# A change to a kernel

A Trainium2 kernel in Tile. Each change is traced through the code before it is run; then its result is given, and at the end why.

## The inputs

From the reference program:

~~~python
D_MODEL = 1024
BATCH = 1
SEQ = 512
DEPTH = 2
CHUNK = 64
N_MEM = 256
N_A_LAYERS = DEPTH // 2
N_B_LAYERS = DEPTH - N_A_LAYERS
MAIN_WIDTH = 3 * D_MODEL // 4
MEM_WIDTH = D_MODEL // 4
MIX_WIDTH = MAIN_WIDTH + MEM_WIDTH
HG_HEAD_DIM = 128
HG_HEADS = MAIN_WIDTH // HG_HEAD_DIM
FOX_HEAD_DIM = 64
FOX_HEADS = MAIN_WIDTH // FOX_HEAD_DIM
MEM_HEADS = 4
MEM_HEAD_DIM = MEM_WIDTH // MEM_HEADS
D_FF = 2816
Q_BLOCK = 128
EPS = 1e-6
A_IN_WIDTH = 4 * MAIN_WIDTH + MEM_WIDTH
B_IN_WIDTH = 2 * MAIN_WIDTH + MEM_WIDTH
KV_WIDTH = 2 * MAIN_WIDTH + FOX_HEADS
GRID_W = 64
N_EVEN = (DEPTH + 1) // 2
N_ODD = DEPTH // 2
DA_HEADS = 4
DA_HEAD_DIM = 64
DA_WIDTH = DA_HEADS * 2 * DA_HEAD_DIM
T5_BUCKETS = 32
T5_MAX_DIST = 128
LRU_WIDTH = D_MODEL // 2
LRU_BLOCKS = 8
LRU_BLOCK = LRU_WIDTH // LRU_BLOCKS
CONV_W = 4
CONV_PAD = (2, 1)
LRU_C = 8.0
EVEN_IN = 4 * DA_WIDTH + 2 * LRU_WIDTH
EVEN_MIX = DA_WIDTH + LRU_WIDTH
NA_HEADS = 16
NA_HEAD_DIM = 64
NA_WIN_R = 8
NA_WIN_C = 16
def setup_inputs(seed=0):
    out = dict(first_inputs(seed))
    for name, value in second_inputs(seed + 1).items():
        if name != "x":
            out[name + "_2"] = value
    return out
def setup_inputs(seed=0):
    import zlib
    import numpy as np
    out = dict(_drawn_inputs(seed))
    spreads = {}
    factors = {'ffn1_norm': 4.46,
     'mix_norm': 3.684,
     'mem_norm': 8.0,
     'mem_q_gain': 8.0,
     'mem_k_gain': 8.0,
     'hgrn_o_gain': 5.535,
     'fox_q_gain': 8.0,
     'kv_norm': 8.0,
     'fox_f_bias': 7.115,
     'fox_k_gain': 8.0,
     'ffn2_norm': 5.402,
     'ada_b_2': 3.726,
     'norm_g_2': 7.919,
     'final_g_2': 8.479,
     't5_table_2': 4.631,
     'da_lam_2': 8.0,
     'da_subln_g_2': 8.0,
     'lru_conv_b_2': 6.0,
     'lru_b_a_2': 28.131,
     'lru_b_x_2': 8.0,
     'na_rpb_2': 8.0}
    for name, (base, spread) in spreads.items():
        noise = np.random.default_rng([zlib.crc32(name.encode()), seed]).standard_normal(out[name].shape)
        drawn = base * np.exp(spread * noise) if base else spread * noise
        out[name] = __import__('jax').numpy.asarray(drawn.astype(out[name].dtype))
    for name, factor in factors.items():
        out[name] = (out[name] * factor).astype(out[name].dtype)
    return out
~~~

## The kernel

This version passes the check below. Parts that the changes do not touch are left out, as marked.

~~~python
import math
from contextlib import ExitStack
import numpy as np
import concourse.bass as bass
import concourse.tile as tile
from concourse import mybir
from concourse._compat import with_exitstack
F32 = mybir.dt.float32
F32R = mybir.dt.float32r
BF16 = mybir.dt.bfloat16
I32 = mybir.dt.int32
AF = mybir.ActivationFunctionType
ALU = mybir.AluOpType
AX = mybir.AxisListType
P = 128
S = 512
D = 1024
KT = D // P
NMEM = 256
# ... lines 20 to 26 stand in the diff
NA_W = 624
NA_TAB = 46 * 15
NA_QB = ((0, 1), (0, 1, 2), (1, 2, 3), (2, 3))
NA_PV = (((1, 0, 3), (0, 0, 2), (2, 1, 3), (3, 2, 3)), ((2, 3, 4), (3, 3, 4)))
T5_LEN = 1024
def param_columns():
    cols, at = {}, 0
    for name, n in (
# ... lines 35 to 44 left out
def pack_params(inputs):
    rows = []
    for name, (_, n) in PCOL.items():
# ... lines 48 to 55 left out
        rows.append(a.reshape(n, P))
# ... lines 57 to 64 left out
def constants():
    p = np.arange(P)
    parts = {"ident": np.eye(P)}
    parts["heads64"] = (p[:, None] // 64 == p[None, :] // 64) / 64.0
    t = np.arange(S)
    parts["chunk"] = np.broadcast_to((t % 64 != 0).astype(float), (P, S))
    masks = []
    for lv in LEVELS:
        t2 = p[p % (2 * lv) >= lv]
        m = (p[:, None] // (2 * lv) == t2[None, :] // (2 * lv)) & (p[:, None] % (2 * lv) < lv)
        masks.append(np.tile(m, (1, 4)))
# ... lines 76 to 89 left out
    at, where = 0, {}
# ... lines 91 to 96 left out
def tile_model(ctx: ExitStack, tc: tile.TileContext, A, out, dbg=None):
    nc = tc.nc
    V, SC, G, TE, DMA = nc.vector, nc.scalar, nc.gpsimd, nc.tensor, nc.sync
    cpool = ctx.enter_context(tc.tile_pool(name="cpool", bufs=1))
    xpool = ctx.enter_context(tc.tile_pool(name="xpool", bufs=1))
    hpool = ctx.enter_context(tc.tile_pool(name="hpool", bufs=8))
    wpool = ctx.enter_context(tc.tile_pool(name="wpool", bufs=3))
    spool = ctx.enter_context(tc.tile_pool(name="spool", bufs=2))
    psum = ctx.enter_context(tc.tile_pool(name="psum", bufs=2, space=bass.MemoryType.PSUM))
    dram = ctx.enter_context(tc.tile_pool(name="dram", bufs=1, space=bass.MemoryType.DRAM))
    class Phase:
        def __init__(self, name, slots):
            self.name, self.slots = name, slots
        def __enter__(self):
            self.cm = tc.tile_pool(name=self.name, bufs=self.slots)
            self.pool = self.cm.__enter__()
            return self
        def __exit__(self, *e):
            return self.cm.__exit__(*e)
        def slot(self, name, dt=F32):
            return self.pool.tile([P, S], dt, tag="slot", name=name)
        def tile(self, shape, name, bufs=1, dt=F32):
            return self.pool.tile(shape, dt, tag=name, name=name, bufs=bufs)
    def bank(tag, name):
        return psum.tile([P, S], F32, tag=tag, name=name)
    def const(dst, key, rows=P, cols=slice(None)):
        at, n = CCOL[key]
        DMA.dma_start(dst, A["const"][0:rows, at:at + n][:, cols])
        return dst
    par = cpool.tile([P, NPAR], F32, name="par")
    DMA.dma_start(par, A["params"])
    def pc(name, i=0, n=1):
        at = PCOL[name][0] + i
        return par[:, at:at + n]
    def filled(shape, value, name):
        t = cpool.tile(shape, F32, name=name)
        G.memset(t, value)
        return t
    ident = cpool.tile([P, P], F32, name="ident")
    heads64 = cpool.tile([P, P], F32, name="heads64")
# ... lines 137 to 142 left out
    def split(dst_hi, dst_lo, src):
        SC.activation(dst_hi, src, AF.Copy)
        V.tensor_tensor(dst_lo, src, dst_hi.bitcast(F32), op=ALU.subtract)
    ahead = [0]
    def load_w(src):
        nk, nc_ = src.shape[1], src.shape[2]
        n = nk * nc_
        raw = wpool.tile([P, 1024], F32, tag="wr", name="wr")
        wh = wpool.tile([P, 1024], F32R, tag="wh", name="wh")
        wl = wpool.tile([P, 1024], F32R, tag="wl", name="wl")
        DMA.dma_start(raw[:, 0:n].rearrange("p (k c) -> p k c", k=nk), src)
# ... lines 154 to 164 stand in the diff
        for j, k in enumerate(ks):
            hi, lo = h[k]
            for i, (a, b) in enumerate(((hi, wh), (hi, wl), (lo, wh))):
                TE.matmul(ps, lhsT=a[:, tcols], rhs=b[:, j, :], start=k == first and i == 0, stop=k == last and i == 2)
    def proj(src, tiles, h, evac, tag="mm", n=S, k0=0, after=None, pre=(), steps=None):
        nk = len(h)
        tiles = list(tiles)
        tags = (tag,) if isinstance(tag, str) else tag
        for at in range(0, len(tiles), 2):
            pair = []
            for m in tiles[at:at + 2]:
# ... lines 176 to 184 stand in the diff
            if at == 0 and after is not None:
                after()
            for i, (m, ps, w) in enumerate(pair):
                evac(at + i, ps[:, 0:n])
    def proj_t(src, chunks, h, evac, blocks, tag="mm"):
        n = src.shape[3]
        per = 1024 // n
        groups = [range(k, min(k + per, KT)) for k in range(0, KT, per)]
        for c in chunks:
            w = [load_w(src[c][:, ks[0]:ks[-1] + 1, :]) for ks in groups]
            for b in range(blocks):
                ps = bank(tag, "ps_projt")
                for wj, ks in zip(w, groups):
                    mm3t(ps[:, 0:n], wj, h, ks, slice(b * P, b * P + P), 0, KT - 1)
                evac(c, b, ps[:, 0:n])
    def rsqrt(dst, src, soon=False):
        rows, n = src.shape
        t = spool.tile([P, S], F32, tag="sqh", name="nwt", bufs=3)[0:rows, 0:n]
        SC.activation(dst, src, AF.Abs_reciprocal_sqrt, bias=eps)
        if soon:
            V.scalar_tensor_tensor(t, src, EPS, dst, op0=ALU.add, op1=ALU.mult)
# ... lines 206 to 209 left out
        V.scalar_tensor_tensor(t, src, EPS, t, op0=ALU.add, op1=ALU.mult)
        V.tensor_scalar(t, t, -0.5, 1.5, op0=ALU.mult, op1=ALU.add)
        V.tensor_tensor(dst, dst, t, op=ALU.mult)
    class Rms:
        def __init__(self, tiles, n, last=False):
            self.n, self.last = n, None
            self.acc = acc = spool.tile([P, S], F32, tag="sqacc", name="sqacc", bufs=1)
            for k, t in enumerate(tiles):
                if last and k == len(tiles) - 1:
                    self.last = spool.tile([P, S], F32, tag="sq", name="sq", bufs=2)
                    SC.activation(self.last[:, 0:n], t, AF.Square)
                elif k == 0:
                    SC.activation(acc[:, 0:n], t, AF.Square)
                else:
                    sq = spool.tile([P, S], F32, tag="sq", name="sq", bufs=2)
                    SC.activation(sq[:, 0:n], t, AF.Square)
                    V.tensor_tensor(acc[:, 0:n], acc[:, 0:n], sq[:, 0:n], op=ALU.add)
        def finish(self, b=None):
            n = self.n
            ps = bank("lg", "ps_stat")
            TE.matmul(ps[:, 0:n], lhsT=all_d, rhs=self.acc[:, 0:n], start=True, stop=self.last is None)
            if self.last is not None:
                TE.matmul(ps[:, 0:n], lhsT=all_d, rhs=self.last[:, 0:n], start=False, stop=True)
            self.b = spool.tile([P, S], F32, tag="rb", name="rb", bufs=1) if b is None else b
            rsqrt(self.b[:, 0:n], ps[:, 0:n], soon=True)
# ... lines 235 to 241 left out
    def h_tile():
        return [hpool.tile([P, S], F32R, tag=t, name=t) for t in ("hi", "lo")]
    def gained(tiles, gain, n=S, new=h_tile):
        res = []
        for k, t in enumerate(tiles):
            hi, lo = new()
# ... lines 248 to 251 left out
    def head_rms(src, n=S, per=2):
        r = spool.tile([P, S], F32, tag="sqh", name="sqh", bufs=3)[:, 0:n]
        SC.activation(r, src, AF.Square)
        ps = bank("acc", "ps_head")[:, 0:n]
        TE.matmul(ps, lhsT=heads64 if per == 2 else heads128, rhs=r, start=True, stop=True)
# ... lines 257 to 259 left out
    for k in range(KT):
        x.append(xpool.tile([P, S], F32, tag=f"x{k}", name=f"x{k}"))
    def dump(name, tiles, n=S):
        if dbg and name in dbg:
            for k, t in enumerate(tiles):
                DMA.dma_start(dbg[name][k * P:k * P + P, 0:n], t)
    def ffn(f, l, side=None, rms=None, pre=None):
        wg, wu, wd = (A[f"{f}_w_{n}"][l] for n in ("gate", "up", "down"))
        with Phase(f"{f}_{l}", 24) as ph:
            h = gained(x, lambda k: pc(f + "_norm", 8 * l + k))
            known = rms is not None
            if not known:
                rms = Rms(x, S)
            for part, (t0, nt) in enumerate(FFN_PARTS):
                hid = []
                for m in range(t0, t0 + nt):
                    w_g, w_u = pre if pre and m == 0 else (load_w(wg[m]), load_w(wu[m]))
                    pg, pu = bank("mm", "ps_g"), bank("pt", "ps_u")
                    for ks in ((range(7), range(7, 8)) if m == 0 else (range(8),)):
                        mm3(pg, w_g, h, ks, 0, 7)
                        mm3(pu, w_u, h, ks, 0, 7)
                    if m == 0 and not known:
                        rms.finish()
                    g = ph.tile([P, S], "fg", bufs=2)
                    u = ph.tile([P, S], "fu", bufs=2)
                    V.tensor_tensor(g, pg, rms.b, op=ALU.mult)
                    SC.activation(g, g, AF.Silu)
                    V.tensor_tensor(u, pu, rms.b, op=ALU.mult)
                    V.tensor_tensor(u, g, u, op=ALU.mult)
                    hi = ph.slot("hid_hi", F32R)
                    lo = ph.slot("hid_lo", F32R)
                    split(hi, lo, u)
                    hid.append((hi, lo))
                def evac(m, ps):
                    V.scalar_tensor_tensor(x[m], ps, 0.5, x[m], op0=ALU.mult, op1=ALU.add)
                proj(wd, range(KT), hid, evac, tag=("acc", "lg"), k0=t0)
                if side is not None:
                    side(ph, part)
    def mixed_tile(src):
        hi, lo = h_tile()
        split(hi, lo, src)
        return hi, lo
    def residual(w, mixed):
        def evac(m, ps):
            V.tensor_tensor(x[m], ps, x[m], op=ALU.add)
        proj(w, range(KT), mixed, evac, tag=("acc", "mm"))
    def mem_kv(ph, l, mt, rms):
        if l == 0:
            for k in range(0, KT, 2):
                t = ph.tile([P, S], "memT", bufs=4)
                DMA.dma_start(t.rearrange("p (j n) -> p j n", j=2),
                              A["memT"][k * P:k * P + 2 * P, :].rearrange("(j p) n -> p j n", p=P))
                mt += [t[:, 0:NMEM], t[:, NMEM:S]]
        mh = gained(mt, lambda k: pc("mem_norm", 8 * l + k), NMEM,
                    lambda: [ph.tile([P, NMEM], "mh_" + t, bufs=8, dt=F32R) for t in ("hi", "lo")])
        if l == 0:
            rms.append(Rms(mt, NMEM))
            rms[0].finish(ph.tile([P, NMEM], "mem_rb"))
            rms[0].finish_col()
        r = rms[0]
        km = cpool.tile([P, 2, NMEM], F32, name=f"km{l}")
        vm = cpool.tile([P, 2, 256], F32, name=f"vm{l}")
        def evac_k(m, ps):
            v = ph.tile([P, NMEM], "km_raw", bufs=2)
            V.tensor_tensor(v, ps, r.b, op=ALU.mult)
            V.scalar_tensor_tensor(km[:, m, :], v, pc("mem_k_gain", l), head_rms(v, NMEM), op0=ALU.mult, op1=ALU.mult)
        def evac_v(c, b, ps):
            SC.activation(vm[:, b, :], ps, AF.Identity, scale=r.col[:, b:b + 1])
        proj(A["w_mem_k"][l], range(2), mh, evac_k, n=NMEM)
        proj_t(A["w_mem_v"][l], range(1), mh, evac_v, 2)
        return km, vm
    qgain = {}
    for name, l in (("mem_q_gain", 0), ("mem_q_gain", 1), ("fox_q_gain", 0)):
        t = cpool.tile([P, 1], F32, name=f"{name}{l}_s")
        V.tensor_scalar(t, pc(name, l), 0.125, None, op0=ALU.mult)
        qgain[name, l] = t
    def mem_queries(new, w, t0, h, rms, l):
        res = []
        def evac(m, ps):
            v = new()
            V.tensor_tensor(v, ps, rms.b, op=ALU.mult)
            V.scalar_tensor_tensor(v, v, qgain["mem_q_gain", l], head_rms(v), op0=ALU.mult, op1=ALU.mult)
            res.append(v)
        proj(w, range(t0, t0 + 2), h, evac)
        return res
    def mem_attention(q, kv, new_k, new_p, new_t):
        km, vm = kv
        keys, po = {}, {}
        def logits(hd):
            i, j = hd // 2, hd % 2
            if j == 0:
                kz = new_k().rearrange("p (j n) -> p j n", j=2)
                G.memset(kz, 0.0)
                for jj in range(2):
                    r = slice(64 * jj, 64 * jj + 64)
                    V.tensor_copy(kz[r, jj, :], km[r, i, :])
# ... lines 356 to 360 left out
            for half in range(2):
                pl = bank("lg", "ps_ml")
                p3 = pl.rearrange("p (b n) -> p b n", b=2)
                for b in range(2):
                    t0 = (2 * half + b) * P
                    TE.matmul(p3[:, b, :], lhsT=q[i][:, t0:t0 + P], rhs=kz[:, j, :], start=True, stop=True)
                V.tensor_reduce(mx[:, 2 * half:2 * half + 2], p3, axis=AX.X, op=ALU.max, negate=True)
                pp = new_p().rearrange("p (j n) -> p j n", j=2)
                for b in range(2):
                    t = 2 * half + b
                    SC.activation(pp[:, b, :], p3[:, b, :], AF.Exp, bias=mx[:, t:t + 1], accum_out=sm[:, t:t + 1])
                rs = sm[:, 2 * half:2 * half + 2]
# ... lines 373 to 405 left out
        for first, second in items:
# ... lines 407 to 412 left out
        SC.activation(t, z, AF.Tanh, scale=0.5)
        V.scalar_tensor_tensor(t, t, 1.0, z, op0=ALU.add, op1=ALU.mult)
# ... lines 415 to 419 left out
        SC.activation(e, e, AF.Exp, scale=-1.0)
        V.tensor_scalar(y, e, 2.0, None, op0=ALU.add)
        V.reciprocal(y, y)
        V.tensor_tensor(y, y, e, op=ALU.mult)
        V.tensor_tensor(y2, y, y, op=ALU.mult)
# ... lines 425 to 428 left out
        V.tensor_tensor(s, s, y, op=ALU.mult)
        V.tensor_scalar(s, s, 2.0, None, op0=ALU.mult)
        return s
    def hgrn_mixer(ph):
# ... lines 433 to 438 left out
        V.tensor_tensor(lb, lg, lg, op=ALU.subtract)
        SC.activation(lb, lb, AF.Exp)
        V.reciprocal(lb1, lb)
        V.tensor_tensor(lb, lb, lb1, op=ALU.mult)
        V.tensor_tensor(lb, lb, lb, op=ALU.subtract)
        V.tensor_scalar(lb1, lb, -1.0, 1.0, op0=ALU.mult, op1=ALU.add)
        h = gained(x, lambda k: pc("mix_norm", k))
        rms = Rms(x, S)
        ahead[0] = 200
        def pair(name, bufs):
            return ph.tile([P, 2, S], name, bufs=bufs)
        def inputs(i):
            z, q, v = pair("hz", 2), pair("hq", 2), ph.tile([P, 4, 256], "hv", bufs=2)
            def scaled(dst, by):
                def evac(m, ps):
# ... lines 454 to 457 left out
            first = i == 0
# ... lines 459 to 464 left out
        def gates(i, z, q, v):
# ... lines 466 to 487 left out
            ends = ph.tile([P, 16], "hends", bufs=2)
# ... lines 489 to 563 left out
        def evac_g(m, ps):
# ... lines 565 to 568 left out
            th = tanhs()
# ... lines 570 to 577 left out
    def shared_kv(ph):
# ... lines 579 to 586 left out
        rms = Rms(x, S)
        def evac_k(m, ps):
# ... lines 589 to 595 left out
        bias = ph.tile([P, 12], "fbias")
# ... lines 597 to 608 left out
        V.tensor_scalar(z, z, 0.0, None, op0=ALU.min)
        V.tensor_tensor(z, z, ls, op=ALU.subtract)
# ... lines 611 to 616 left out
        on = ph.tile([12, S], "fon")
# ... lines 618 to 625 left out
    def fox_mixer(ph):
# ... lines 627 to 646 left out
        rms = Rms(x, S)
        def evac_q(m, ps):
# ... lines 649 to 655 left out
        proj(w, range(6), h, evac_q, tag=("mm", "pt"), after=rms.finish)
# ... lines 657 to 662 left out
        def logits(hd):
# ... lines 664 to 668 left out
            for t in range(4):
# ... lines 670 to 678 left out
                pr.append(p)
            return pr
        def values(hd, pr):
            i, j = hd // 2, hd % 2
            if j == 0:
                po[i] = bank("acc", "ps_fo")
            for s in range(4):
                ptr = bank("pt", "ps_ft")
                for t in range(s, 4):
                    TE.transpose(ptr[:, t * P:t * P + P], pr[t][:, s * P:s * P + P], ident)
                pT = ph.tile([P, S], "fpT", bufs=3)
                (V.tensor_copy if s % 2 else SC.copy)(pT[:, s * P:], ptr[:, s * P:])
                TE.matmul(po[i][64 * j:64 * j + 64, s * P:], lhsT=vt[s][:, hd * 64:hd * 64 + 64], rhs=pT[:, s * P:],
                          start=s == 0, stop=s == 3)
            if j == 1:
                o = ph.slot("fo")
                SC.activation(o, po[i], AF.Copy, scale=0.5)
                outs.append(o)
        qm = mem_queries(tiles_of(ph, "fqm", 2), w, 12, h, rms, 1)
        items = [(lambda hd=hd: logits(hd), lambda was, hd=hd: values(hd, was)) for hd in range(12)]
        mem = mem_attention(qm, kvs[1], *(tiles_of(ph, *t) for t in (("fka", 2), ("fqa", 12), ("fpT", 3))))
        for i in range(6):
            first, second = items[2 * i + 1]
            items[2 * i + 1] = (first, lambda was, second=second, i=i: (second(was), proj(w, [6 + i], h, evac_g)))
# ... lines 703 to 705 left out
        residual(A["w_out"][1], finish_mixed(outs + qm))
    mods = [cpool.tile([P, 24], F32, name=f"mod{l}") for l in range(2)]
    gains = [cpool.tile([P, 8], F32, name=f"gain{l}") for l in range(2)]
    shifted = [cpool.tile([P, 2], F32, name=f"shifted{l}") for l in range(2)]
    sh_scr = dram.tile([2, D], F32, name="sh_scr")
    def modulation(l):
        held = []
        def parts(ph, part):
            if part == 0:
                ca = ph.tile([P, D], f"ca{l}")
                DMA.dma_start(ca, A["c_2"].partition_broadcast(P))
                SC.activation(ca, ca, AF.Silu)
                held.append(ca)
            ca = held[0]
            for i in range(8 * part, 8 * part + 8):
                raw = ph.tile([P, D], "adaw", bufs=3)
                DMA.dma_start(raw, A["ada_w_2"][l, i * P:i * P + P, :])
                V.tensor_tensor_reduce(raw, raw, ca, 1.0, 0.0, ALU.mult, ALU.add, mods[l][:, i:i + 1])
            if part == 2:
                V.tensor_tensor(mods[l], mods[l], pc("ada_b_2", 24 * l, 24), op=ALU.add)
                DMA.dma_start(sh_scr[l].rearrange("(k p) -> p k", p=P), mods[l][:, 0:8])
# ... lines 727 to 733 stand in the diff
        def tokens(t):
            return t if view is None else view(t)
        w = [load_w(src[m]) for m in tiles]
        raw = []
        for k in range(KT):
            hi, lo = h_tile()
            SC.activation(ordered(hi), tokens(x[k]), AF.Copy, scale=gs[:, k:k + 1])
            V.scalar_tensor_tensor(ordered(lo), tokens(x[k]), gs[:, k:k + 1], ordered(hi.bitcast(F32)), op0=ALU.mult,
                                   op1=ALU.subtract)
# ... lines 743 to 767 stand in the diff
            t = ph.tile([P, S], "kz", bufs=4)
            r = slice(64 * j, 64 * j + 64)
            G.memset(t[64 - 64 * j:128 - 64 * j, :], 0.0)
            copy(t[r, :], src[r, :])
            pair.append(t)
        return pair
    nlam, subg = (cpool.tile([P, 1], F32, name=n) for n in ("nlam", "subg"))
    sp_p, sp_n = (cpool.tile([P, 8], F32, name=n) for n in ("sp_p", "sp_n"))
    t5_scr = dram.tile([4, T5_LEN], F32, name="t5_scr")
    def prepare(ph, part):
        if part:
            if part == 1:
                for l in range(2):
                    sh = ph.tile([P, D], "shb", bufs=1)
                    DMA.dma_start(sh, sh_scr[l].partition_broadcast(P))
                    for j in range(2):
                        t = ph.tile([P, D], "shw", bufs=2)
                        DMA.dma_start(t, A["first_w_t"][l, j])
# ... lines 786 to 791 left out
        ps = bank("lg", "ps_lam")
        TE.matmul(ps[:, 0:2], lhsT=ones, rhs=lam2, start=True, stop=True)
        SC.activation(lam2, ps[:, 0:2], AF.Exp)
        lam_init = 0.8 - 0.6 * math.exp(-0.3 * 0)
        V.tensor_tensor(nlam, lam2[:, 1:2], lam2[:, 0:1], op=ALU.subtract)
        V.tensor_scalar(nlam, nlam, lam_init, None, op0=ALU.subtract)
        V.tensor_scalar(subg, pc("da_subln_g_2"), 1.0 - lam_init, None, op0=ALU.mult)
        for j in range(2):
# ... lines 800 to 802 left out
            TE.matmul(ps[0:4, :], lhsT=pc("t5_table_2", 0, 4)[0:32], rhs=hot[0:32, :], start=True, stop=True)
            row = ph.tile([P, S], "t5row", bufs=2)
            SC.copy(row[0:4, :], ps[0:4, :])
            DMA.dma_start(t5_scr[:, j * S:j * S + S], row[0:4, :])
        sp = ph.tile([P, 8], "sp")
        lam = pc("lru_lambda_2", 0, 8)
        ls = log1p_exp_neg_abs(ph, lam, [P, 8])
        V.tensor_scalar(sp, lam, -1.0, 0.0, op0=ALU.mult, op1=ALU.max)
        V.tensor_tensor(sp, sp, ls, op=ALU.add)
        V.tensor_scalar(sp_p, sp, 8.0, None, op0=ALU.mult)
        V.tensor_scalar(sp_n, sp, -8.0, None, op0=ALU.mult)
    def even_mixer(ph):
        w = A["even_w_in_2"]
        mod = mods[0]
        bd = ph.tile([P, 16, P], "bd")
        G.memset(bd, 0.0)
        for ty, src in enumerate((A["lru_w_a_2"], A["lru_w_x_2"])):
            for r in range(2):
                for half in range(2):
# ... lines 822 to 828 stand in the diff
                G.memset(t[64 - 64 * j:128 - 64 * j, :].bitcast(F32), 0.0)
        def evac_x(m, ps, bias=None):
            if bias is None:
                xb = ph.tile([P, S], "xb")
                SC.copy(xb, ps)
            else:
                xb = ps
                V.tensor_scalar(xb, xb, bias, None, op0=ALU.add)
            t = ph.slot("xc")
            V.tensor_scalar(t, xb, pc("lru_conv_w_2", 8 + m), pc("lru_conv_b_2", m), op0=ALU.mult, op1=ALU.add)
            for tap, d in ((0, -2), (1, -1), (3, 1)):
                lo, hi = max(0, -d), S - max(0, d)
# ... lines 841 to 846 stand in the diff
                    pg = bank("pt" if r else "lg", "ps_lru")
                    TE.matmul(pg, lhsT=bd[:, 8 * ty + 4 * r + m, :], rhs=xc[m], start=True, stop=True)
                    ga = ph.slot("lru_g")
# ... lines 850 to 864 stand in the diff
            for m, r in which:
                SC.activation(th[m, r], th[m, r], AF.Sqrt)
            for m, r in which:
                ga, gx = lru[m, r, 0], lru[m, r, 1]
                V.tensor_tensor(gx, gx, th[m, r], op=ALU.mult)
                rev = slice(None, None, -1 if r else None)
                V.tensor_tensor_scan(th[m, r][:, rev], ga[:, rev], gx[:, rev], 0.0, op0=ALU.mult, op1=ALU.add)
            for m in ms:
                V.tensor_tensor(xc[m], th[m, 0], th[m, 1], op=ALU.add)
        qs, ks, vv = [], [], {}
        def evac_q(m, ps):
            hi, lo = (ph.slot("dq", F32R) for _ in range(2))
            SC.activation(hi, ps, AF.Copy, scale=0.125)
            V.scalar_tensor_tensor(lo, ps, 0.125, hi.bitcast(F32), op0=ALU.mult, op1=ALU.subtract)
            qs.append((hi, lo))
        def evac_k(m, ps):
            t = ph.slot("dk")
            SC.copy(t, ps)
            ks.append(t)
        def evac_v(c, b, ps):
# ... lines 885 to 899 stand in the diff
            wr = ph.tile([P, 896], "t5r", bufs=2)
            DMA.dma_start(wr, bass.AP(tensor=t5_scr.tensor, offset=t5_scr.offset + hd * T5_LEN + 1,
                                      ap=[[1, P], [1, 896]]))
            wt = wr[:, ::-1]
            for j in range(2):
                r = slice(64 * j, 64 * j + 64)
                hi, lo = kz[j]
                split(hi[r, :], lo[r, :], ks[hd][r, :])
            at = []
            for t in range(4):
                mx = spool.tile([P, 2], F32, tag="mx", name="mx")
                sm = spool.tile([P, 2], F32, tag="sm", name="sm")
                pm = []
                for j in range(2):
# ... lines 914 to 916 left out
                    for i, (a, b) in enumerate(((qh, kh), (qh, kl), (ql, kh))):
                        TE.matmul(pl, lhsT=a[:, cols], rhs=b, start=i == 0, stop=i == 2)
                    p = ph.tile([P, S], "dp1", bufs=2) if j else ph.slot("dp0")
                    V.tensor_tensor_reduce(p, pl, wt[:, 384 - t * P:896 - t * P], 1.0, -3.0e38, ALU.add, ALU.max,
                                           mx[:, j:j + 1])
                    pm.append(p)
                V.tensor_scalar(mx, mx, -1.0, None, op0=ALU.mult)
                for j in range(2):
                    SC.activation(pm[j], pm[j], AF.Exp, bias=mx[:, j:j + 1], accum_out=sm[:, j:j + 1])
# ... lines 926 to 929 left out
                at.append(pm[0])
            return at
        def values(hd, at):
            po = bank("acc", "ps_do")
            for s in range(4):
                ptr = bank("pt", "ps_dt")
                for t in range(4):
                    TE.transpose(ptr[:, t * P:t * P + P], at[t][:, s * P:s * P + P], ident)
                pT = ph.tile([P, S], "dpT", bufs=2)
                (V.tensor_copy if s % 2 else SC.copy)(pT, ptr)
                TE.matmul(po, lhsT=vv[hd // 2, s // 2][:, s % 2, (hd % 2) * P:(hd % 2) * P + P], rhs=pT, start=s == 0,
                          stop=s == 3)
            o = ph.slot("do")
            SC.copy(o, po)
            outs.append(o)
        def mixed_slots(src):
            hi, lo = ph.slot("mix_hi", F32R), ph.slot("mix_lo", F32R)
            split(hi, lo, src)
            return hi, lo
        mixed, gs = [None] * 8, []
        def evac_gl(m, ps):
# ... lines 951 to 954 left out
            mixed[4 + m] = mixed_slots(o)
        def evac_ga(m, ps):
            gs.append(ph.slot("dga"))
            silu2(gs[-1], ps)
        def second(hd, was):
            values(hd, was)
            if hd < 2:
                proj(w, range(20 + 2 * hd, 22 + 2 * hd), h, lambda m, ps: evac_gl(2 * hd + m, ps))
                return
            if hd == 3:
                for o in outs:
                    V.scalar_tensor_tensor(o, o, subg, head_rms(o, per=1), op0=ALU.mult, op1=ALU.mult)
            proj(w, range(12 + 2 * hd - 4, 14 + 2 * hd - 4), h, evac_ga)
        staggered([(lambda hd=hd: logits(hd), lambda was, hd=hd: second(hd, was)) for hd in range(4)])
        for m in range(4):
            V.scalar_tensor_tensor(outs[m], gs[m], 0.5, outs[m], op0=ALU.mult, op1=ALU.mult)
            mixed[m] = mixed_slots(outs[m])
        def evac(m, ps):
            V.scalar_tensor_tensor(x[m], ps, mod[:, 16 + m:17 + m], x[m], op0=ALU.mult, op1=ALU.add)
        proj(A["even_w_out_2"], range(KT), mixed, evac, tag=("acc", "mm"))
    def view_rows(t):
        return t.rearrange("p (r c) -> p c r", c=64)
    def odd_mixer(ph):
        w = A["odd_w_in_2"]
        mod = mods[1]
        nam = const(ph.tile([P, CCOL["na"][1]], "nam"), "na")
        view = view_rows
        prs = []
        for i in range(2):
            row = []
            for qb, (c0, n) in enumerate(NA_COLS):
                s0, s1 = (c0 * 8) // P, -(-(c0 + n) * 8 // P)
                t = ph.tile([P, (s1 - s0) * P], f"nap{i}_{qb}")
                G.memset(t, 0.0)
                row.append((t, s0, c0 * 8 - s0 * P))
            prs.append(row)
        raws = []
        for i in range(2):
            t = ph.tile([P, 465], f"nraw{i}")
            G.memset(t[:, 0:7], 0.0)
            raws.append(t)
        vv = {}
        def evac_v(c, b, ps):
            if b % 2 == 0:
                vv[c, b // 2] = ph.slot("nv").rearrange("p (b n) -> p b n", b=2)
            SC.copy(vv[c, b // 2][:, b % 2, :], ps)
        def logits(hd, q, kz):
            raw = raws[hd % 2]
            src = A["rpb"]
            DMA.dma_start(raw[:, 7:465], bass.AP(tensor=src.tensor, offset=src.offset + hd * NA_TAB,
                                                 ap=[[15, 16], [1, 8], [1, 458]]))
            near = raw[:, ::-1].rearrange("p (k d) -> p k d", d=15)[:, :, 0:8]
            bias = ph.tile([P, NA_W], "nbias", bufs=2)
            for (at, qb) in zip(NA_OFF, (0, 1, 3)):
                n = NA_COLS[qb][1]
                k0 = 8 if qb == 0 else 0
                b3, m3 = (t[:, at:at + 8 * n].rearrange("p (k d) -> p k d", d=8) for t in (bias, nam))
                G.tensor_tensor(b3, near[:, k0:k0 + n, :], m3, op=ALU.add)
# ... lines 1013 to 1015 left out
            for qb, (c0, n) in enumerate(NA_COLS):
# ... lines 1017 to 1019 left out
                TE.matmul(pl[:, 0:n], lhsT=q[:, qb * P:qb * P + P], rhs=kz[:, c0 * 8:c0 * 8 + n], start=True, stop=True)
                p = t[:, off:off + n]
                at = NA_OFF[(0, 1, 1, 2)[qb]]
                V.tensor_tensor_reduce(p, pl[:, 0:n], bias[:, at:at + n], 1.0, -3.0e38, ALU.add, ALU.max,
                                       mx[:, qb:qb + 1])
                ps_.append(p)
            V.tensor_scalar(mx, mx, -1.0, None, op0=ALU.mult)
            for qb, p in enumerate(ps_):
                SC.activation(p, p, AF.Exp, bias=mx[:, qb:qb + 1], accum_out=sm[:, qb:qb + 1])
            V.reciprocal(sm, sm)
            for qb, p in enumerate(ps_):
                V.tensor_scalar(p, p, sm[:, qb:qb + 1], None, op0=ALU.mult)
        def values(hd, po):
            pT = []
            for s in range(4):
                ptr = bank("pt", "ps_nt")
                qbs = NA_QB[s]
                for qb in qbs:
                    t, s0, _ = prs[hd % 2][qb]
                    TE.transpose(ptr[:, qb * P:qb * P + P], t[:, (s - s0) * P:(s - s0 + 1) * P], ident)
# ... lines 1040 to 1042 left out
                pT.append(d)
            r = slice(64 * (hd % 2), 64 * (hd % 2) + 64)
            for group in NA_PV:
                for g, (s, lo, hi) in enumerate(group):
                    TE.matmul(po[r, lo * P:hi * P],
                              lhsT=vv[hd // 4, s // 2][:, s % 2, (hd % 4) * 64:(hd % 4) * 64 + 64],
                              rhs=pT[s][:, lo * P:hi * P], start=g == 0, stop=g == len(group) - 1)
        outs, po, late = [], {}, []
        qs, kz, gs = {}, {}, {}
        def first_q(m, ps, bias):
            t = ph.tile([P, S], "nq", bufs=3)
            V.tensor_scalar(t, ps, bias, 0.125, op0=ALU.add, op1=ALU.mult)
            qs[m] = t
        def inputs(i2):
            def evac_q(m, ps):
                t = ph.tile([P, S], "nq", bufs=3)
                SC.activation(t, ps, AF.Copy, scale=0.125)
                qs[2 * i2 + m] = t
            def evac_k(m, ps):
# ... lines 1062 to 1068 stand in the diff
                inputs(i // 2)
            logits(hd, qs[i], kz[i][hd % 2])
        def evac_g(i, ps):
            t = ph.tile([P, S], "ng", bufs=2)
            silu2(t, ps)
            V.scalar_tensor_tensor(outs[i], t, 0.5, outs[i], op0=ALU.mult, op1=ALU.mult)
        def second(hd, _):
            i = hd // 2
            if hd % 2 == 0:
                po[i] = bank("acc", "ps_no")
            values(hd, po[i])
            if hd % 2 == 1:
                o = ph.slot("no")
# ... lines 1082 to 1088 stand in the diff
        mixed = []
        for o in outs:
            hi, lo = h_tile()
            split(view_rows(hi), view_rows(lo), o.rearrange("p (c r) -> p c r", r=8))
            mixed.append((hi, lo))
        def evac(m, ps, cols=slice(None)):
            V.scalar_tensor_tensor(x[m][:, cols], ps, mod[:, 16 + m:17 + m], x[m][:, cols], op0=ALU.mult, op1=ALU.add)
        w = A["odd_w_out_2"]
        proj(w, range(KT - 2), mixed, evac, tag=("acc", "mm"))
        pre = [load_w(w[m]) for m in (KT - 2, KT - 1)]
        acc = ph.slot("acc_y")
        for k in range(KT - 2):
            if k == 0:
                SC.activation(acc, x[k], AF.Square)
            else:
                sq = ph.slot("sq_y")
                SC.activation(sq, x[k], AF.Square)
                V.tensor_tensor(acc, acc, sq, op=ALU.add)
        spans = [slice(0, 256), slice(256, 512)]
        rb, last, y = ph.slot("rb_y"), [ph.slot("sq_z") for _ in range(2)], [ph.slot("y") for _ in range(KT)]
        for i, cols in enumerate(spans):
            proj(w, range(KT - 2, KT), [(hi[:, cols], lo[:, cols]) for hi, lo in mixed],
                 lambda m, ps: evac(KT - 2 + m, ps, cols), tag="mm" if i else "acc", n=256, pre=pre)
            ps = bank("lg", "ps_stat")[:, 0:256]
            TE.matmul(ps, lhsT=all_d, rhs=acc[:, cols], start=True, stop=False)
            for m, sq in zip((KT - 2, KT - 1), last):
                SC.activation(sq[:, cols], x[m][:, cols], AF.Square)
                TE.matmul(ps, lhsT=all_d, rhs=sq[:, cols], start=False, stop=m == KT - 1)
            rsqrt(rb[:, cols], ps, soon=True)
        for cols in spans:
            for k in range(KT):
                V.scalar_tensor_tensor(y[k][:, cols], x[k][:, cols], pc("final_g_2", k), rb[:, cols], op0=ALU.mult,
                                       op1=ALU.mult)
                DMA.dma_start(out[k * P:k * P + P, cols], y[k][:, cols])
    mt, mrms, kvs = [], [], []
    def memory(ph, part):
        if part < 2:
            kvs.append(mem_kv(ph, part, mt, mrms))
    def modulations(ph, part):
        for m in mod_parts:
            m(ph, part)
    mod_parts = [modulation(0), modulation(1)]
    pre = [load_w(A["ffn1_w_gate"][0][0])]
    for k in range(KT):
        DMA.dma_start(x[k], A["xT"][k * P:k * P + P, :])
        if k == 1:
            pre.append(load_w(A["ffn1_w_up"][0][0]))
    const(heads64, "heads64")
    const(ident, "ident")
    ffn("ffn1", 0, memory, pre=pre)
    dump("x1", x)
    with Phase("hgrn", 2) as ph:
        hgrn_mixer(ph)
    dump("x2", x)
    ffn("ffn2", 0, modulations)
    dump("x3", x)
    with Phase("kv", 12) as ph:
        rms = shared_kv(ph)
    ffn("ffn1", 1, rms=rms)
    dump("x4", x)
    with Phase("fox", 14) as ph:
        fox_mixer(ph)
    dump("x5", x)
    ffn("ffn2", 1, prepare)
    dump("x6", x)
    with Phase("even", 25) as ph:
        even_mixer(ph)
    dump("x7", x)
    with Phase("odd", 20) as ph:
        odd_mixer(ph)
def pack(w, m=P):
    *lead, k, c = w.shape
    n = len(lead)
    w = w.reshape(*lead, k // P, P, c // m, m)
    return w.transpose(*range(n), n + 2, n + 1, n, n + 3)
def layout(inputs):
    a = {k: np.asarray(v) for k, v in inputs.items()}
    o = {"xT": a["x"][0].T, "memT": a["mem"][0].T, "params": pack_params(a), "const": CONST}
    for f in ("ffn1", "ffn2"):
# ... lines 1168 to 1180 left out
    for n in ("even_w_in_2", "even_w_out_2", "odd_w_in_2", "odd_w_out_2"):
# ... lines 1182 to 1186 left out
    for n in ("lru_w_a_2", "lru_w_x_2"):
# ... lines 1188 to 1205 left out
~~~

## The check

Each version is built for the chip and then run in the instruction-level simulator with its race detector on. The run must end, and the outputs must be finite and agree with the reference within bounds. A version can fail by a data race, a semaphore race, a deadlock, NaN or inf, wrong values, a read of memory that it has not written, or a refusal by the build. The simulator fills memory that was never written with NaN and refuses most reads of bytes that still belong to an earlier tile. Tile gives a tile its slot at its first write; tiles of one tag take their slots in the order in which the code first writes them, while other ready work may be reordered; a deadlock over slots is found when the kernel is built.

## Change 1, to the kernel above

~~~diff
--- before.py
+++ after.py
@@ -20,7 +20,7 @@
 DFF = 2816
 EPS = 1e-6
 NEG = -1.0e30
-SINGLE = [range(k, k + 1) for k in range(KT)]
+BY_PARTS = [((k,), (0, 1)) for k in range(KT)] + [((k,), (2,)) for k in range(KT)]
 FFN_PARTS = ((0, 8), (8, 8), (16, 6))
 NA_COLS = ((0, 23), (8, 31), (24, 31), (40, 24))
 NA_OFF = (0, 184, 432)
@@ -154,11 +154,12 @@
         with tc.high_priority(ahead[0]):
             split(wh[:, 0:n], wl[:, 0:n], raw[:, 0:n])
         return [t[:, 0:n].rearrange("p (k c) -> p k c", k=nk) for t in (wh, wl)]
-    def mm3(ps, w, h, ks, first, last):
+    def mm3(ps, w, h, ks, first, last, parts=(0, 1, 2)):
         wh, wl = w
         for k in ks:
             hi, lo = h[k]
-            for i, (a, b) in enumerate(((wh, hi), (wl, hi), (wh, lo))):
+            for i in parts:
+                a, b = ((wh, hi), (wl, hi), (wh, lo))[i]
                 TE.matmul(ps, lhsT=a[:, k, :], rhs=b, start=k == first and i == 0, stop=k == last and i == 2)
     def mm3t(ps, w, h, ks, tcols, first, last):
         wh, wl = w
@@ -176,9 +177,9 @@
                 got = pre[len(pair)] if at == 0 and pre else load_w(src[m][:, k0:k0 + nk, :])
                 pair.append((m, bank(tags[at // 2 % len(tags)], "ps_proj"), got))
             if at == 0 and len(pair) == 2:
-                for ks in steps or (range(nk - 1), range(nk - 1, nk)):
+                for step in steps or ((range(nk - 1),), (range(nk - 1, nk),)):
                     for m, ps, w in pair:
-                        mm3(ps[:, 0:n], w, h, ks, 0, nk - 1)
+                        mm3(ps[:, 0:n], w, h, step[0], 0, nk - 1, *step[1:])
             else:
                 for m, ps, w in pair:
                     mm3(ps[:, 0:n], w, h, range(nk), 0, nk - 1)
@@ -727,7 +728,7 @@
                 V.tensor_scalar(gains[l], mods[l][:, 8:16], 1.0, None, op0=ALU.add)
                 V.tensor_tensor(gains[l], gains[l], pc("norm_g_2", 8 * l, 8), op=ALU.mult)
         return parts
-    def modulated(l, src, tiles, evac, slot, view=None):
+    def modulated(l, src, tiles, then, evac, slot, view=None):
         mod, gs = mods[l], gains[l]
         def ordered(t):
             return t if view is None else t.rearrange("p (c r) -> p c r", r=8)
@@ -743,25 +744,23 @@
             raw.append((hi, lo))
         rms = Rms(x, S, last=True)
         pair = [bank("mm", "ps_proj") for _ in w]
-        for k in range(KT):
-            for ps, w2 in zip(pair, w):
-                mm3(ps, w2, raw, (k,), 0, KT - 1)
-            if k == 2:
-                rms.finish()
-        res = []
-        for k in range(KT):
-            t = slot("xn")
-            hi, lo = h_tile()
-            shift = mod[:, k:k + 1]
+        mm3(pair[0], w[0], raw, range(5), 0, KT - 1)
+        rms.finish()
+        mm3(pair[0], w[0], raw, range(5, KT), 0, KT - 1)
+        mm3(pair[1], w[1], raw, range(KT), 0, KT - 1)
+        pre = [load_w(src[m]) for m in then]
+        res = [h_tile() for _ in range(KT)]
+        ts = [slot("xn") for _ in range(KT)]
+        for k, (t, (hi, _)) in enumerate(zip(ts, res)):
             V.scalar_tensor_tensor(ordered(t), tokens(x[k]), gs[:, k:k + 1], tokens(rms.b), op0=ALU.mult, op1=ALU.mult)
-            SC.activation(hi, t, AF.Identity, bias=shift)
-            V.scalar_tensor_tensor(lo, t, shift, hi.bitcast(F32), op0=ALU.add, op1=ALU.subtract)
-            res.append((hi, lo))
+            SC.activation(hi, t, AF.Identity, bias=mod[:, k:k + 1])
+        for k, (t, (hi, lo)) in enumerate(zip(ts, res)):
+            V.scalar_tensor_tensor(lo, t, mod[:, k:k + 1], hi.bitcast(F32), op0=ALU.add, op1=ALU.subtract)
         for j, ps in enumerate(pair):
             t = slot("xn")
             V.tensor_tensor(ordered(t), ordered(ps), tokens(rms.b), op=ALU.mult)
             evac(j, t, shifted[l][:, j:j + 1])
-        return res
+        return res, pre
     def padded_keys(ph, src, copy):
         pair = []
         for j in range(2):
@@ -822,7 +821,7 @@
                     DMA.dma_start(
                         bd[64 * half:64 * half + 64, 8 * ty + 4 * r:8 * ty + 4 * r + 4, 64 * half:64 * half + 64],
                         src[r, half].rearrange("i c d -> c i d"))
-        xc, lru = [], {}
+        xc, lru, th = [], {}, {}
         kz = [[ph.tile([P, S], f"kz{j}{i}", dt=F32R) for i in range(2)] for j in range(2)]
         for j in range(2):
             for t in kz[j]:
@@ -841,6 +840,8 @@
                 V.scalar_tensor_tensor(t[:, lo:hi], xb[:, lo + d:hi + d], pc("lru_conv_w_2", 4 * tap + m), t[:, lo:hi],
                                        op0=ALU.mult, op1=ALU.add)
             xc.append(t)
+        sps = ph.tile([P, 8], "sps")
+        V.tensor_copy(sps, sp_p)
         def lru_gates(m):
             for r in range(2):
                 for ty in range(2):
@@ -850,15 +851,15 @@
                     SC.activation(ga, pg, AF.Sigmoid, bias=pc("lru_b_a_2" if ty == 0 else "lru_b_x_2", 4 * r + m))
                     lru[m, r, ty] = ga
                 V.tensor_tensor(lru[m, r, 1], lru[m, r, 1], xc[m], op=ALU.mult)
+                tag, n = (("lth", 4), ("lth", 4), ("dp1", 2), ("dpT", 2))[m]
+                th[m, r] = ph.tile([P, S], tag, bufs=n)
+                SC.activation(th[m, r], lru[m, r, 0], AF.Tanh, scale=sps[:, 4 * r + m:4 * r + m + 1])
         def lru_scan(ms):
+            V.tensor_copy(sps, sp_n)
             which = [(m, r) for m in ms for r in range(2)]
-            th = {}
-            for m, r in which:
-                th[m, r] = ph.tile([P, S], "lth", bufs=4)
-                SC.activation(th[m, r], lru[m, r, 0], AF.Tanh, scale=sp_p[:, 4 * r + m:4 * r + m + 1])
             for m, r in which:
                 ga = lru[m, r, 0]
-                SC.activation(ga, ga, AF.Exp, scale=sp_n[:, 4 * r + m:4 * r + m + 1])
+                SC.activation(ga, ga, AF.Exp, scale=sps[:, 4 * r + m:4 * r + m + 1])
                 a2 = ph.tile([P, S], "la2")
                 V.tensor_tensor(a2, ga, ga, op=ALU.mult)
                 V.scalar_tensor_tensor(th[m, r], a2, 1.0, th[m, r], op0=ALU.add, op1=ALU.mult)
@@ -885,15 +886,15 @@
             if b % 2 == 0:
                 vv[c, b // 2] = ph.slot("dv").rearrange("p (b n) -> p b n", b=2)
             SC.copy(vv[c, b // 2][:, b % 2, :], ps)
-        h = modulated(0, w, (16, 17), evac_x, ph.slot)
-        proj(w, range(18, 20), h, lambda m, ps: evac_x(2 + m, ps), tag="acc", steps=SINGLE)
-        for m in range(4):
-            lru_gates(m)
-        proj(w, range(4), h, evac_q)
+        h, pre = modulated(0, w, (16, 17), (18, 19), evac_x, ph.slot)
+        proj(w, range(18, 20), h, lambda m, ps: evac_x(2 + m, ps), tag="acc", steps=BY_PARTS, pre=pre)
+        for i in range(2):
+            proj(w, range(2 * i, 2 * i + 2), h, evac_q, tag=("mm", "acc")[i])
+            lru_gates(2 * i)
+            lru_gates(2 * i + 1)
         proj(w, range(4, 8), h, evac_k)
-        lru_scan(range(2))
+        lru_scan(range(4))
         proj_t(A["even_w_in_2_v"], range(2), h, evac_v, 4)
-        lru_scan(range(2, 4))
         lru_out = xc
         outs = []
         def logits(hd):
@@ -1062,7 +1063,8 @@
                 kz[2 * i2 + m] = padded_keys(ph, ps, V.tensor_copy)
             if i2:
                 proj(w, range(2 * i2, 2 * i2 + 2), h, evac_q)
-            proj(w, range(8 + 2 * i2, 10 + 2 * i2), h, evac_k, tag="mm" if i2 else "acc", steps=None if i2 else SINGLE)
+            proj(w, range(8 + 2 * i2, 10 + 2 * i2), h, evac_k, tag="mm" if i2 else "acc", steps=None if i2 else BY_PARTS,
+                 pre=() if i2 else pre)
         def first(hd):
             i = hd // 2
             if i and i % 2 == 0 and hd % 2 == 0:
@@ -1082,7 +1084,7 @@
                 SC.copy(o, po[i])
                 outs.append(o)
                 proj(w, [24 + i], h, lambda m, ps: evac_g(i, ps))
-        h = modulated(1, w, (0, 1), first_q, ph.slot, view)
+        h, pre = modulated(1, w, (0, 1), (8, 9), first_q, ph.slot, view)
         inputs(0)
         proj_t(A["odd_w_in_2_v"], range(4), h, evac_v, 4)
         staggered([(lambda hd=hd: first(hd), lambda was, hd=hd: second(hd, was)) for hd in range(16)])
~~~

### Trace

1. The hunks, in order.
- `SINGLE` becomes `BY_PARTS`: sixteen steps, eight `((k,), (0, 1))`, then eight `((k,), (2,))`.
- `mm3` gains `parts`, the products to issue.
- `proj` unpacks each step as `step[0]`, `*step[1:]`.
- `modulated` gains `then`. It issues the raw matmuls in blocks around `rms.finish()`, preloads weights from wpool (`wr`, `wh`, `wl`, 3 each), and takes 8 `hi`/`lo` pairs and 8 "xn" slots up front. It returns two values.
- `even_mixer`: `th` moves outward and `sps` [P, 8] is new, filled from `sp_p`. The Tanh moves into `lru_gates`, on tags `lth` (4), `dp1` (2) and `dpT` (2).
- `lru_scan` rewrites `sps` from `sp_n`, and Exp scales by `sps`.
- The body alternates query projections (banks "mm", then "acc") with gates, then runs one `lru_scan(range(4))` after the keys.
- `odd_mixer`: `pre` and `BY_PARTS` for the keys of `inputs(0)`.

2. Does `BY_PARTS` keep one start and one stop per group? For k=0, parts (0, 1): i=0 gives `start=True`, i=1 gives neither. A middle step, k=4, has neither. In the second half k=0, i=2 has `start=False`, and k=7, i=2 gives `stop=True`, the final matmul of that bank. Each of the 24 products is issued once. The two members of a pair hold different bank tiles, so one `start` does not clear the other's bits, which the Trainium skill's page on PSUM says would happen within one bank and quadrant. The default steps `(range(nk - 1),)` make `step[1:]` empty, so all three parts run. Sound.

3. `modulated`, PSUM part. pair[0] gets k=0..4, then `rms.finish()` opens an "lg" bank, then k=5..7; pair[1] gets k=0..7. The start (k=0, i=0) and stop (k=7, i=2) of each are intact. The statistics group sits in another bank. No crossing.

4. Can `res` get its hpool slots? Tags `hi` and `lo` have 8 each, all held by `raw`. The first write of res[0]'s hi needs raw[0] released, which happens after pair[1]'s k=0 products. Those need only `raw` and `w[1]`, both already available. `hi` tiles are first written for k=0..7 and `lo` tiles for k=0..7, the order of the two loops. The eight `ts` are free again after the `lo` pass. No circle there.

5. Weights: `w` holds two of three wpool slots. pre[0] takes the third; pre[1] waits for w[0], released by pair[0]'s last matmul, which needs nothing from `pre`. In the odd mixer `inputs(0)` skips the query projection, so `pre` (8, 9) matches `range(8, 10)`; in the even mixer (18, 19) matches `range(18, 20)`. This closes for both mixers.

6. New operands: `sps[:, 4 * r + m:4 * r + m + 1]` is a [128, 1] fp32 scale in SBUF, which ACTIVATE takes. `V.tensor_copy(sps, sp_p)` precedes every gate in the code, and `sp_p` is written in `prepare`. Tags `dp1` and `dpT` keep `bufs=2` and shape [P, S] in both uses. The two `th` for m=2 fill `dp1`, the two for m=3 fill `dpT`, and `lth` holds the four for m=0, 1. Later users of `dp1` and `dpT` wait for the final `tensor_tensor(xc[m], th[m, 0], th[m, 1])`. By themselves these tags cause no circle, provided the scan can run.

7. Can the scan run? Tag "slot" in `Phase("even", 25)` has 25 slots, and the diff leaves that 25 unchanged. Its tiles, by first write in code order once the "xn" temporaries are over:
- `xc`: 4, live until the LRU output is mixed. Total 4.
- Query pass i=0: `hi, lo = (ph.slot("dq", F32R) for _ in range(2))` for two m: 4. Total 8.
- `lru_gates(0)` and `lru_gates(1)`: `ga = ph.slot("lru_g")` four times each: 8. Total 16.
- Query pass i=1: 4. Total 20.
- `lru_gates(2)`: 4. Total 24.
- `lru_gates(3)`: r=0, ty=0 is the 25th. r=0, ty=1 would be the 26th, r=1 the 27th and 28th.

8. Could an earlier slot be returned first? The `dq` tiles are read in `logits`, whose key operand `ks[hd]` comes from `ph.slot("dk")`, a tile that stands behind the blocked 26th in the same tag. `xc` is needed by the scan and the mix. The "xn" tiles, including the two given to `evac_x` as `xb`, are already dead and not in the 28. That leaves the `lru_g` tiles, released only by `lru_scan`: `ga` and `gx` are last read in `tensor_tensor_scan`.

9. Can `lru_scan` for m=0 run ahead of the blocked gate, as scheduling of ready work permits? Its first line is `V.tensor_copy(sps, sp_n)`, a write to the same tile that every Tanh reads through `scale=sps[...]`. Tile tracks write-after-read, so this copy must follow all eight Tanhs. The last, th[3, 1], reads lru[3, 1, 0], the 27th slot. The Exp of every m reads `sps` after the copy, so even m=0 cannot start.

10. The circle: the 26th slot waits for a release by `tensor_tensor_scan` of some (m, r). That scan waits for an Exp, which waits for the copy into `sps`. The copy waits for Tanh of (3, 1), which waits for the Sigmoid writing the 27th slot, behind the 26th.

11. Does the old order total the same 28, making this count suspect? It had xc 4, gates 16, dq 8, also 28. But there the scales were `sp_p` and `sp_n`, separate tiles never rewritten. `lru_scan(range(2))` needed only gates of m=0, 1, which came within the first 20 slots, and `lth`, `la2`. It could go ahead while the 26th waited, and returned eight slots. The single reused `sps` removes that escape. Would another order of first writes help? Four `dq` placed after the gates would leave 24, but first writes within a tag follow the code, and the code puts query pass i=1 before `lru_gates(2)`.

12. Remaining: `lru_scan(range(4))` uses a single `la2` buffer in turn, each released by its own reads. The projection of pass i=1 on "acc" takes two banks after the x projections leave them. Neither adds another fault.

13. Weighing: arithmetic of the matmul groups, preloads and scales holds. The slot demand of 28 against 25, with releases gated by the rewrite of `sps`, is a circular wait on every schedule that keeps the tag's order. The forecast is that the build finds a deadlock over slots in the even mixer before any value is computed.

Verdict before the run: it deadlocks (chance of passing: 4 in 100).

### Result

The version deadlocked.

~~~text
DeadlockException: Deadlock detected!
Tile t5r_16453 (needed by I-16454, InstDMACopy from kernel.py::902) is waiting for a slot of tag 't5r' (without tag= or offset=, a tile's tag is its name) of pool 'even' (bufs=2); all of that tag's slots are held by t5r_16160, t5r_16250.
Tile lru_g_15715 (needed by I-15716, InstActivation from kernel.py::851) is waiting for a slot of tag 'slot' of pool 'even' (bufs=25); all of that tag's slots are held by dq_15565, dq_15566, dq_15569, dq_15570, dq_15679, dq_15680, dq_15683, dq_15684, lru_g_15575, lru_g_15579, lru_g_15586, lru_g_15590, lru_g_15597, lru_g_15601, lru_g_15608, lru_g_15612, lru_g_15689, lru_g_15693, lru_g_15700, lru_g_15704, lru_g_15711, xc_15426, xc_15434, xc_15491, xc_15498.
Tile ps_proj_15803 (needed by I-15811, InstMatmult from kernel.py::163) is waiting for a slot of tag 'mm' of pool 'psum' (bufs=2); all of that tag's slots are held by ps_proj_15737, ps_proj_15744.
Tile wh_15931 (needed by I-15934, InstActivation from kernel.py::144) is waiting for a slot of tag 'wh' (without tag= or offset=, a tile's tag is its name) of pool 'wpool' (bufs=3); all of that tag's slots are held by wh_15798, wh_15805, wh_15925.
Tile wr_16375 (needed by I-16378, InstDMACopy from kernel.py::153) is waiting for a slot of tag 'wr' (without tag= or offset=, a tile's tag is its name) of pool 'wpool' (bufs=3); all of that tag's slots are held by wr_15930, wr_16042, wr_16048.
If the tiles on a line above must be live at the same time, raise bufs= for their tag or give some of them another tag.
  line 1204, in kernel: with tile.TileContext(nc) as tc:
~~~

## Trying a fix

Steps 7 to 10 found this. Tag 'slot' (bufs=25) is held by eight dq, thirteen lru_g and four xc; lru_g_15715 is the 26th of step 7. A repair must put at most 25 slots before the last Tanh; issuing each gate pair before its query pass does.

~~~diff
--- before.py
+++ after.py
@@ -890,7 +890,7 @@
         proj(w, range(18, 20), h, lambda m, ps: evac_x(2 + m, ps), tag="acc", steps=BY_PARTS, pre=pre)
         for i in range(2):
-            proj(w, range(2 * i, 2 * i + 2), h, evac_q, tag=("mm", "acc")[i])
             lru_gates(2 * i)
             lru_gates(2 * i + 1)
+            proj(w, range(2 * i, 2 * i + 2), h, evac_q, tag=("mm", "acc")[i])
         proj(w, range(4, 8), h, evac_k)
         lru_scan(range(4))
~~~

Slots up to the last gate are now 4 xc, 8 lru_g, 4 dq and 8 lru_g, 24 of 25, so all eight Tanhs can run, then the copy into sps and the scan. The second query pass may wait for slots, but the scan needs none of its tiles. Arithmetic and space stay the same. The risk is a later fault in the even or odd mixer that this deadlock hid. Chance of passing: 88 in 100.

The patched version passed the check.

The run confirms that 24 slots before the scan suffice and shows no second fault; it was not run on a chip. The patch cures the circular wait. It gives up each query pass standing ahead of its gates, and three `dq` tiles now wait for the scan. "A repair must put at most 25 slots" is too strong: `scale=sp_n[...]` in the Exp would also let the scan of the first gates start and return slots.

## Why change 1 failed

The rule is Tile's: a slot is given at the first write, first writes of one tag follow the code, and a write to a tile waits for its earlier reads. The `sps` link comes from the code, since the message names only tags and holders. Before the change `sp_p` and `sp_n` were never rewritten, so `lru_scan(range(2))` could return eight slots while the 26th request, a `dq` tile, waited; all sixteen gate tiles had their slots within the first 20.

On a chip. The build stops while the instructions are being ordered, so no program exists and nothing reaches a chip.

The trace in hindsight. Steps 7 to 10 decided it, and the run of the failing version bears out their count. Steps 8 and 9 supply what the message leaves out, that no holder can be released while the copy into `sps` waits. Step 11 rightly says that four `dq` placed after the gates would leave 24; the patched version uses this by changing the code's order. The waits for `t5r`, 'mm', `wh` and `wr` were likely work queued behind the same circle, as none remains in the patched version. That version keeps `BY_PARTS`, the preloads in `modulated` and the spread of `th` over three tags, and passes, which supports steps 2 to 6.

To carry over. When a change makes two stages share one rewritten operand tile or merges scans into one, count the slots live at the rewrite, in code order of first writes, against `bufs`, and check that a release does not wait behind a later request of the same tag.
